# A change to a kernel

A Trainium2 kernel in raw Bass. Each change is traced through the code before it is run; then its result is given, and at the end why.

## The inputs

From the reference program:

~~~python
D_MODEL = 1024
BATCH = 1
SEQ = 256
DEPTH = 1
DEC_BATCH = 1
DEC_SEQ = 1024
PAST_LEN = 128
SSD_D_INNER = 1024
SSD_HEAD_DIM = 64
SSD_N_HEADS = SSD_D_INNER // SSD_HEAD_DIM
SSD_N_GROUPS = 2
SSD_D_STATE = 64
SSD_CONV = 5
SSD_CHUNK = 128
SSD_CONV_DIM = SSD_D_INNER + 2 * SSD_N_GROUPS * SSD_D_STATE
ATTN_HEADS = 8
ATTN_HEAD_DIM = 64
ATTN_V_DIM = 2 * ATTN_HEAD_DIM
ATTN_QK_WIDTH = ATTN_HEADS * 2 * ATTN_HEAD_DIM
ATTN_V_WIDTH = ATTN_HEADS * ATTN_V_DIM
Q_BLOCK = 128
REL_BUCKETS = 32
REL_MAX_DIST = 128
PEER_N_KEYS = 128
PEER_N_EXPERTS = PEER_N_KEYS * PEER_N_KEYS
PEER_HEADS = 8
PEER_D_KEY = 128
PEER_TOPK = 16
PEER_TOKEN_BLOCK = 128
IN_WIDTH = SSD_D_INNER + SSD_CONV_DIM + 2 * SSD_N_HEADS + 2 * ATTN_QK_WIDTH + ATTN_V_WIDTH + 2 * D_MODEL
EPS = 1e-6
kernel_name = "hybrid_ssd_diffattn_peer_encoder"
~~~

The reference program's inputs, by name, type and shape:

~~~text
x_prompt: float32 [1, 256, 1024]
x_sample: float32 [1, 1024, 1024]
rel_bias: float32 [32, 8]
norm1_gain: float32 [1, 1024]
w_in: float32 [1, 1024, 7456]
conv_w: float32 [1, 5, 1, 1280]
conv_b: float32 [1, 1280]
dt_bias_f: float32 [1, 16]
dt_bias_b: float32 [1, 16]
a_log_f: float32 [1, 16]
a_log_b: float32 [1, 16]
d_skip: float32 [1, 16]
ssd_norm_gain: float32 [1, 1024]
w_ssd_proj: float32 [1, 1024, 1024]
q_norm_gain: float32 [1, 64]
k_norm_gain: float32 [1, 64]
lambda_q1: float32 [1, 64]
lambda_k1: float32 [1, 64]
lambda_q2: float32 [1, 64]
lambda_k2: float32 [1, 64]
subln_gain: float32 [1, 128]
w_attn_proj: float32 [1, 1024, 1024]
w_out: float32 [1, 1024, 1024]
norm2_gain: float32 [1, 1024]
peer_w_q: float32 [1, 1024, 1024]
peer_sub_keys: float32 [1, 2, 128, 64]
peer_u: float32 [1, 16384, 1024]
peer_v: float32 [1, 16384, 1024]
~~~

## The kernel

This version passes the check below. Parts that the changes do not touch are left out, as marked.

~~~python
import math
from contextlib import ExitStack
import concourse.bass as bass
from concourse import mybir
F32 = mybir.dt.float32
U32 = mybir.dt.uint32
ALU = mybir.AluOpType
ACT = mybir.ActivationFunctionType
AX = mybir.AxisListType
P = 128
D = 1024
DC = D // P
PROMPT, SAMPLE = 256, 1024
T = PROMPT + SAMPLE
TB = T // P
SEQS = ((0, PROMPT), (PROMPT, SAMPLE))
SPANS = ((0, 512), (512, 512), (1024, 256))
EPS = 1e-6
SSD_HEADS, SSD_HD, STATE = 16, 64, 64
HEADS, HD = 8, 64
CONV = 5
CONV_TILES = 10
ROW_Z, ROW_XBC, ROW_Q, ROW_K, ROW_GS, ROW_GA = 0, 1024, 2304, 3328, 4352, 5376
PROJ_TILES = 50
# ... lines 25 to 32 left out
    def __init__(self, eng, sem, base=0):
        self.eng, self.sem, self.n = eng, sem, base
# ... lines 35 to 54 left out
def constants(nc, ctx):
    c = Consts(nc)
    c.ident = ctx.enter_context(nc.sbuf_tensor("ident", [P, P], F32))
    c.ones = ctx.enter_context(nc.sbuf_tensor("ones", [P, P], F32))
    c.exchange = ctx.enter_context(nc.sbuf_tensor("exchange", [P, P], F32))
    filled = ctx.enter_context(nc.semaphore("c_filled"))
    shaped = ctx.enter_context(nc.semaphore("c_shaped"))
    with nc.Block() as block:
        @block.gpsimd
        def _(pool):
            pool.memset(c.ones[:], 1.0).then_inc(filled, 1)
            pool.wait_ge(filled, 1)
            pool.affine_select(out=c.ident[:], in_=c.ones[:], compare_op=ALU.is_equal, fill=0.0, base=0,
                               pattern=[[-1, P]], channel_multiplier=1).then_inc(shaped, 1)
            pool.affine_select(out=c.exchange[:], in_=c.ones[:], compare_op=ALU.is_equal, fill=0.0, base=1 - P,
                               pattern=[[1, P]], channel_multiplier=1).then_inc(shaped, 1)
            pool.wait_ge(shaped, 2)
    return c
def project(nc, c, x, gain1, w_feat, w_v, w_dt, feat, v_tok, dt_tok):
    with ExitStack() as ctx:
        sb = lambda n, s, d=F32: ctx.enter_context(nc.sbuf_tensor(n, s, d))
        sem = c.semaphore
        FR = mybir.dt.float32r
        PASSES = ((0, 0), (0, 1), (1, 0))
        x_in = [sb(f"x_in{b}", [P, D]) for b in range(2)]
# ... lines 80 to 91 left out
        turned = [ctx.enter_context(nc.psum_tensor(f"turned{b}", [P, 4, P], F32)) for b in range(2)]
# ... lines 93 to 96 left out
        ms_done, x_scaled, x_turned = sem("p_ms_done"), sem("p_x_scaled"), sem("p_x_turned")
# ... lines 98 to 104 left out
        stored = [c.software_semaphore(f"p_stored{b}") for b in range(2)]
# ... lines 106 to 111 left out
        with nc.Block() as block:
# ... lines 113 to 238 left out
            def _(pe):
                def tile_part(s, b, half):
                    t0, tn = SPANS[s]
                    if s == 0 and half == 0:
                        pe.wait_ge(w_lo, b + 1)
                    if b == 0 and half == 0:
                        for q in range(2):
                            pe.wait_ge(x_lo[q], (t0 + tn) // P)
# ... lines 247 to 253 left out
                for n in range(TB):
# ... lines 255 to 257 left out
                    for q in range(2):
# ... lines 259 to 262 left out
                        last.then_inc(x_turned, 1)
# ... lines 264 to 293 left out
            def _(pool):
                def part_lo(piece, b, hi, lo):
                    pool.wait_ge(w_hi, piece + 1)
                    nc.gpsimd.tensor_tensor(lo, raw[b][:], hi.bitcast(F32), ALU.subtract).then_inc(w_lo, 1)
                def x_part_lo(n):
                    at = (slice(None), slice(0, 4), slice(n * P, (n + 1) * P))
                    pool.wait_ge(x_hi, 2 * n + 1)
                    nc.gpsimd.tensor_tensor(xn[1][at], xt[0][:], xn[0][at].bitcast(F32), ALU.subtract).then_inc(x_lo[0], 1)
# ... lines 302 to 309 left out
                nc.gpsimd.tensor_tensor(wdt[1][:], wdt_raw[:], wdt[0][:].bitcast(F32), ALU.subtract).then_inc(dt_lo, 1)
                def store(n, b, i):
                    pool.wait_ge(evacuated[b], i + 1)
                    pool.dma_start(feat[bass.ds(n * P, P), :], out[b][:]).then_inc(stored[b], 16)
# ... lines 314 to 335 left out
def ssd(nc, c, feat, dt_tok, conv_w, conv_b, vec32, d_col, gain, yn_feat):
    QUADS, C4 = 4, 4 * SSD_HD
    EB = 4
    PADW = 2 * (CONV - 1) + T
    CONVW = PADW - (CONV - 1)
    CONV_AT = ((0, 0, PROMPT), (PROMPT + 4, PROMPT, SAMPLE))
    steps = []
    for t0, n in SEQS:
# ... lines 344 to 367 stand in the diff
        a = sb("a", [P, TB, 32])
        ncs = sb("ncs", [P, 2, TB, 16])
        wst = sb("wst", [P, 2, TB, 16])
        dec = sb("dec", [P, TB, 16])
        xpad = [sb(f"xpad{j}", [P, PADW]) for j in range(2)]
        cacc = [sb(f"cacc{j}", [P, CONVW]) for j in range(2)]
        bT, cT = sb("bT", [P, T]), sb("cT", [P, T])
        b_tok = sb("b_tok", [P, TB, P])
# ... lines 376 to 410 stand in the diff
        z_done, dve_q = sem("s_z_done"), sem("s_dve_q")
        sq_done, sum_done, root_done = sem("s_sq_done"), sem("s_sum_done"), sem("s_root_done")
        norm_done, out_stored, sem_recip = sem("s_norm_done"), sem("s_out_stored"), sem("s_recip_done")
        ncs_f = ncs.rearrange("p d c h -> p d (c h)")
        wst_f = wst.rearrange("p d c h -> p d (c h)")
        row_b = ROW_XBC + D
        with nc.Block() as block:
            @block.sync
            def _(sp):
# ... lines 420 to 423 left out
                sp.dma_start(v32[:], vec32.unsqueeze(0).broadcast_to([P, 2, 32])).then_inc(small_in, 16)
                with nc.allow_non_contiguous_dma(reason="32 step sizes of a token"):
                    sp.dma_start(dt[:], dt_tok.rearrange("(c p) n -> p c n", p=P)).then_inc(small_in, 16)
                sp.wait_ge(masks, 1)
                for j in range(2):
                    for at, t0, n in CONV_AT:
                        sp.dma_start(xpad[j][:, at + 2:at + 2 + n],
                                     feat[row_b + j * P:row_b + (j + 1) * P, t0:t0 + n]).then_inc(bc_in, 16)
                def load_x(q, j):
                    for at, t0, n in CONV_AT:
                        row = ROW_XBC + (2 * q + j) * P
                        sp.dma_start(xpad[j][:, at + 2:at + 2 + n], feat[row:row + P, t0:t0 + n]).then_inc(x_in, 16)
# ... lines 436 to 442 stand in the diff
                sp.wait_ge(act_a, 3)
                for g in range(2):
                    for half in range(2):
                        sp.dma_start(cdup[64 * half:64 * half + 64, g, :], cT[64 * g:64 * g + 64, :]).then_inc(dup_in, 16)
                for j in range(2):
# ... lines 448 to 461 stand in the diff
                sp.wait_ge(out_stored, 8 * 16)
            @block.gpsimd
            def _(pool):
                for j in range(2):
# ... lines 466 to 471 stand in the diff
                    out=out[:], in_=in_[:], compare_op=op, fill=fill, base=0, pattern=[[l, P]], channel_multiplier=k)
                sel(upto, c.ones, ALU.is_ge, 0.0, 1, -1)
# ... lines 474 to 489 stand in the diff
                    weigh(0, k)
                for n in range(LAST):
                    q, ch = divmod(n, TB)
                    pool.wait_ge(ecs_done, n + 1)
                    nc.gpsimd.tensor_tensor(ecs[n % EB][:], ecs[n % EB][:],
                                            cdup[:, q // 2:q // 2 + 1, ch * P:(ch + 1) * P].broadcast_to([P, 4, P]),
# ... lines 496 to 500 left out
            def _(act):
                act.wait_ge(small_in, 96)
                act.wait_ge(dve_a, 2)
                for j, dst in enumerate((bT, cT)):
# ... lines 505 to 507 left out
                    ins.then_inc(act_a, 1)
                act.wait_ge(dve_a, 3)
                nc.scalar.activation(tmp[1][:], tmp[0][:], ACT.Abs).then_inc(act_a, 1)
                act.wait_ge(act_a, 3)
                nc.scalar.activation(tmp[1][:], tmp[1][:], ACT.Exp, scale=-1.0).then_inc(act_a, 1)
                nc.scalar.activation(acol[:], v32[:, 1, :], ACT.Exp).then_inc(act_a, 1)
                act.wait_ge(dve_a, 4)
                nc.scalar.activation(tmp[3][:], tmp[2][:], ACT.Ln).then_inc(act_a, 1)
                act.wait_ge(dve_a, 5)
# ... lines 517 to 526 stand in the diff
                    nc.scalar.activation(cbT[:, k // TB, k % TB, :], py[k % 2][:, 0:P], ACT.Copy).then_inc(act_a, 1)
                def silu_x(q):
                    for j in range(2):
                        act.wait_ge(conv_done, 2 * q + j + 1)
                        for at, t0, n in CONV_AT:
                            ins = nc.scalar.activation(xT[q % 2][j][:, t0:t0 + n], cacc[j][:, at:at + n], ACT.Silu,
# ... lines 533 to 580 stand in the diff
                        act.wait_ge(sum_done, k - 1)
# ... lines 582 to 588 stand in the diff
                pe.wait_ge(act_a, 1)
                for ch in range(TB):
                    if ch >= 2:
# ... lines 592 to 631 stand in the diff
                    if q:
                        pe.wait_ge(scanned, q * NS + k)
                    elif k >= 2:
                        pe.wait_ge(scanned, k - 1)
                    bank = state_bank[1] if q else state_bank[0][k % 2]
                    for d, ch in enumerate(steps[k]):
                        last = nc.tensor.matmul(bank[64 * d:64 * d + 64, :], b_tok[:, ch, 64 * g:64 * g + 64], xw[k % 2][d][:],
                                                start=True, stop=True)
                    last.then_inc(states_done, 1)
                def outputs(n):
                    q, ch = divmod(n, TB)
                    if ch == 0:
                        pe.wait_ge(scanned, (q + 1) * NS)
                    pe.wait_ge(m_done, n + 1)
                    pe.wait_ge(ce_done, n + 1)
                    if n >= 2:
# ... lines 648 to 660 stand in the diff
                    states(0, k)
# ... lines 662 to 675 stand in the diff
                for k in range(8):
# ... lines 677 to 684 stand in the diff
            def _(dve):
                pa = Chain(dve, dve_a)
                dve.wait_ge(small_in, 96)
                dve.wait_ge(bc_in, 64)
# ... lines 689 to 701 left out
                def tap(q, i):
                    j, k = divmod(i, CONV)
                    if k == 0:
                        dve.wait_ge(x_in, (q + 1) * 64)
                        if q:
                            dve.wait_ge(silu_done, 2 * (q - 1) + j + 1)
                        else:
                            dve.wait_ge(act_a, j + 1)
# ... lines 710 to 720 left out
                nc.vector.tensor_tensor(tf[0], dt[:], v32[:, 0:1, :].broadcast_to([P, TB, 32]), ALU.add).then_inc(dve_a, 1)
                dve.wait_ge(act_a, 4)
                nc.vector.tensor_scalar(tf[2], tf[1], 1.0, None, ALU.add).then_inc(dve_a, 1)
                dve.wait_ge(act_a, 6)
# ... lines 725 to 727 left out
                dq.link(nc.vector.tensor_tensor(tf[2], tf[2], dt[:], ALU.add))
                dq.link(nc.vector.tensor_tensor(tf[3], tf[3], dt[:], ALU.add))
                dq.link(nc.vector.reciprocal(tf[2], tf[2]))
                dq.link(nc.vector.tensor_tensor(tf[3], tf[3], tf[2], ALU.mult))
                dq.link(nc.vector.tensor_tensor(tf[3], tf[3], tf[1], ALU.mult))
                dq.link(nc.vector.tensor_scalar(tf[0], tf[0], 0.0, None, ALU.max))
                dq.link(nc.vector.tensor_tensor(dt[:], tf[3], tf[0], ALU.add))
# ... lines 735 to 740 stand in the diff
                dve.wait_ge(pe_a, TB + 2)
# ... lines 742 to 748 stand in the diff
                dve.wait_ge(act_a, 8)
                for d in range(2):
                    ins = nc.vector.tensor_tensor(wst[:, d], wst[:, d], dt[:, :, 16 * d:16 * d + 16], ALU.mult)
# ... lines 752 to 770 stand in the diff
                        dve.wait_ge(scanned, q * NS + k)
                    for d, ch in enumerate(steps[k]):
                        r = slice(64 * d, 64 * d + 64)
                        ins = nc.vector.tensor_tensor(h4(scan_t[r, :]), h4(prev[q % 2][r, ch, :]),
                                                      dec[r, ch, 4 * q:4 * q + 4].unsqueeze(2).broadcast_to([64, 4, 64]), ALU.mult)
                    dq.step(ins)
                def advance(q, k):
                    dq.settle()
                    dve.wait_ge(states_done, q * NS + k + 1)
                    bank = state_bank[1] if q else state_bank[0][k % 2]
                    for d, ch in enumerate((steps[k][0] + 1, steps[k][1] - 1)):
                        r = slice(64 * d, 64 * d + 64)
                        ins = nc.vector.tensor_tensor(prev[q % 2][r, ch, :], scan_t[r, :], bank[r, :], ALU.add)
                    ins.then_inc(scanned, 1)
# ... lines 785 to 791 stand in the diff
                def add_skip(n):
                    q, ch = divmod(n, TB)
                    dve.wait_ge(y_done, n + 1)
                    for j in range(2):
                        ins = nc.vector.scalar_tensor_tensor(
                            out=y_all[:, 2 * q + j, ch * P:(ch + 1) * P], in0=xT[q % 2][j][:, ch * P:(ch + 1) * P],
                            scalar=dcol[:, 2 * q + j:2 * q + j + 1], in1=py[n % 2][:, j * P:(j + 1) * P],
                            op0=ALU.mult, op1=ALU.add)
                    ins.then_inc(y_read, 1)
                def gate_quad(q):
# ... lines 802 to 821 stand in the diff
                    for qn, i in ahead(TAPS_AT, n):
                        if qn + 1 < QUADS:
                            tap(qn + 1, i)
                    for qn, k in scans[:1]:
                        advance(qn, k)
                    if 0 < n <= LAST:
# ... lines 828 to 832 left out
                    for qn, k in scans[1:]:
                        advance(qn, k)
                    if n % TB == 2 and n > TB:
                        gate_quad(n // TB - 1)
# ... lines 837 to 848 stand in the diff
                                                       in1=cacc[g][:, 0:T], op0=ALU.mult, op1=ALU.mult).then_inc(norm_done, 1)
def attention(nc, c, feat, v_tok, rel_bias, bucket_hot, q_gain, k_gain, lam_vecs, sub_gain, o_feat):
    LEFT = SAMPLE - P
    STRIP = LEFT + SAMPLE
    RT = 2 * SAMPLE
    blocks = []
    groups = []
    for t0, n in SEQS:
# ... lines 857 to 870 left out
    EB = 5
    LAG = 3
    POOLED = 640
    assert NB % EB == 0 and NG == 3
    with ExitStack() as ctx:
        sb = lambda n, s, d=F32: ctx.enter_context(nc.sbuf_tensor(n, s, d))
        ps = lambda n, s: ctx.enter_context(nc.psum_tensor(n, s, F32))
        sem = c.semaphore
# ... lines 879 to 883 left out
        ROWS = 32 * len(SPANS)
        half_one = sb("half_one", [P, 2 * ROWS - 2])
        col_one = sb("col_one", [P, 2 * ROWS - 1])
        FR = mybir.dt.float32r
# ... lines 888 to 914 left out
        sums = tr[0].rearrange("p a b -> p (a b)")[0:ROWS, :]
# ... lines 916 to 922 left out
        root_in, root_done, rinv_done = sem("a_root_in"), sem("a_root_done"), sem("a_rinv_done")
        rinv_hi, rinv_lo = sem("a_rinv_hi"), sem("a_rinv_lo")
        picked, spread, spread_read = sem("a_picked"), sem("a_spread"), sem("a_spread_read")
        sc_done = [sem(f"a_sc_done{m}") for m in range(2)]
        sc_read = [sem(f"a_sc_read{m}") for m in range(2)]
        nmx_done, exp_done, dve_q = sem("a_nmx_done"), sem("a_exp_done"), sem("a_dve_q")
# ... lines 929 to 935 left out
        with nc.Block() as block:
            @block.sync
            def _(sp):
                for dst, src in ((rel[:], rel_bias), (hot, bucket_hot), (qg[:], q_gain), (kg[:], k_gain), (sg_[:], sub_gain)):
                    sp.dma_start(dst, src).then_inc(small_in, 16)
                sp.dma_start(lamv[:], lam_vecs.unsqueeze(0).broadcast_to([P, 4, HD])).then_inc(small_in, 16)
                for j in range(4, 16):
                    sp.wait_ge(pre_sq, j - 3)
                    sp.dma_start(landing[j % 4], feat[ROW_Q + j * P:ROW_Q + (j + 1) * P, :]).then_inc(pre_in[j % 4], 16)
# ... lines 945 to 976 left out
            def _(pool):
# ... lines 978 to 988 left out
                for s in range(len(SPANS)):
                    pool.affine_select(out=by_half, in_=by_half, compare_op=ALU.not_equal, fill=1.0, base=-32 * s,
                                       pattern=[[-2, 16], [-1, 2], [0, 64]], channel_multiplier=1)
                    pool.affine_select(out=pick_o[:], in_=pick_o[:], compare_op=ALU.not_equal, fill=1.0, base=-32 * s,
                                       pattern=[[-1, HEADS], [0, P]], channel_multiplier=1).then_inc(pool_c, 1)
# ... lines 994 to 1013 left out
            def _(act):
# ... lines 1015 to 1038 left out
                def keep_output(g, h):
                    q0, qn = groups[g][0], groups[g][1]
# ... lines 1041 to 1049 left out
                def head(h, first=False):
# ... lines 1051 to 1090 left out
            def _(pe):
# ... lines 1092 to 1105 left out
                def spread_norms(h):
# ... lines 1107 to 1110 left out
                    for r in range(6):
                        t0, tn = SPANS[r % 3]
                        if r >= 4:
                            pe.wait_ge(spread_read, 6 * h + r - 3)
                        for j in range(2):
                            rows = slice(32 * (r % 3), 32 * (r % 3) + 32)
# ... lines 1117 to 1119 left out
                def scores(n, h):
                    q0, k0, keys = blocks[n][:3]
                    kn = min(512, keys)
                    for s in range(0, keys, 512):
                        for m in range(2):
                            rows = slice(64 * m, 64 * m + 64)
# ... lines 1126 to 1140 left out
                def values(g, h, part=0, parts=1):
                    _, qn, k0, keys = groups[g]
# ... lines 1143 to 1156 left out
                def head(h, first=False, more=True):
# ... lines 1158 to 1195 left out
                for r in range(3 * HEADS):
                    t0, tn = SPANS[r % 3]
                    if r >= 4:
                        pe.wait_ge(spread_read, 6 * HEADS + r - 3)
                    for j in range(2):
                        rows = slice(32 * (r % 3), 32 * (r % 3) + 32)
# ... lines 1202 to 1205 left out
            def _(dve):
# ... lines 1207 to 1223 left out
                def normalise(h):
# ... lines 1225 to 1229 left out
                    for r in range(6):
                        t0, tn = SPANS[r % 3]
# ... lines 1232 to 1301 left out
    FR = mybir.dt.float32r
# ... lines 1303 to 1305 left out
        sb = lambda n, s, d=F32: ctx.enter_context(nc.sbuf_tensor(n, s, d))
        sem = c.semaphore
# ... lines 1308 to 1444 left out
        sb = lambda n, s, d=F32: ctx.enter_context(nc.sbuf_tensor(n, s, d))
        ps = lambda n, s: ctx.enter_context(nc.psum_tensor(n, s, F32))
        sem = c.semaphore
# ... lines 1448 to 1479 left out
        x_in = [sem(f"r_x_in{b}") for b in range(2)]
# ... lines 1481 to 1488 left out
        shift_done, exp_done, turned, kept, stored = (sem(f"r_{n}") for n in ("shift_done", "exp_done", "turned", "kept", "stored"))
# ... lines 1490 to 1582 left out
                def keep_turned(n):
                    act.wait_ge(turned, n + 1)
                    nc.scalar.activation(out[:, :, n * P:(n + 1) * P], turn_ps[:, 0:3, :], ACT.Copy).then_inc(kept, 1)
# ... lines 1586 to 1805 left out
def spread_gates(nc, c, routed, gates):
# ... lines 1807 to 1810 left out
    ROWS = 3
# ... lines 1812 to 1816 left out
        sb = lambda n, s, d=F32: ctx.enter_context(nc.sbuf_tensor(n, s, d))
        sem = c.semaphore
# ... lines 1819 to 1822 left out
        first = [sb(f"g_first{b}", [P, GRP, KEYS]) for b in range(RING)]
# ... lines 1824 to 1950 left out
def experts(nc, c, xn2_feat, h_tok, hn_tok, gates, gain2_row, expert_tok, gate_tok, u_exp, v_exp, u_rows, y):
    FR = mybir.dt.float32r
    PAIRS = KEYS // 2
    SPAN = ((0, TD // 2), (TD // 2, TD // 2))
# ... lines 1955 to 1957 left out
    HELD = 4
    ORING = 4
    OT, RT = 2 * DB, 2 * (DB - 1)
    NEAR = DB
    RB = 2 * GB
# ... lines 1963 to 1965 left out
    ring = lambda t: t if t < 2 * HELD else t - 2
    bank = lambda t, odd: (RT * odd + ring(t)) % ORING
    assert 2 * RT % ORING == 0 and RB % GB == 0 and TURN % 2 == 0
    with ExitStack() as ctx:
        sb = lambda n, s, d=F32: ctx.enter_context(nc.sbuf_tensor(n, s, d))
        ps = lambda n, s: ctx.enter_context(nc.psum_tensor(n, s, F32))
        sem = c.semaphore
# ... lines 1973 to 1980 left out
        row = [sb(f"e_row{m}", [P, D]) for m in range(RB)]
# ... lines 1982 to 1989 left out
        x_in = [sem(f"e_x_in{k}") for k in range(DC)]
# ... lines 1991 to 2029 left out
                def ahead(p, first=False, more=True):
                    sp.wait_ge(u_lo, 2 * p + 2)
                    load_u(2 * p + 3, 1)
                    if not first:
                        sp.wait_ge(v_lo, 2 * p + 1)
                        load_v(2 * p + 1)
                    sp.wait_ge(v_lo, 2 * p + 2)
                    load_v(2 * p + 2)
                    sp.wait_ge(wt_done, NQ * p + 3)
                    load_g(2 * p + 2, 0)
                    if more:
                        sp.wait_ge(u_lo, 2 * p + 3)
                        load_u(2 * p + 4, 0)
                    sp.wait_ge(wt_done, NQ * p + 4)
                    load_g(2 * p + 3, 1)
# ... lines 2045 to 2342 left out
def encoder_block(nc, a, y):
    def scratch(name, shape):
        return nc.dram_tensor(name, shape, F32, kind="Internal").ap()
    feat = scratch("feat_dram", (PROJ_TILES * P, T))
# ... lines 2347 to 2352 left out
    with ExitStack() as ctx:
        expert_tok = ctx.enter_context(nc.sbuf_tensor("expert_tok", [P, GB, KEYS], U32))
        gate_tok = ctx.enter_context(nc.sbuf_tensor("gate_tok", [P, GB, KEYS], F32))
        with ExitStack() as front:
# ... lines 2357 to 2364 left out
            with nc.sbuf_tensor("xn2", [P, DC, T], F32) as xn2, nc.sbuf_tensor("wo", [P, DC, D], F32) as wo:
# ... lines 2366 to 2380 left out
    first = (0, 1, 2, 3, 4, 5, 6, 7, 8, 12, 16, 23, 32, 46, 64, 91)
# ... lines 2382 to 2433 left out
~~~

## The check

Each version is built for the chip and then run in the instruction-level simulator with its race detector on. The run must end, and the outputs must be finite and agree with the reference within bounds. A version can fail by a data race, a semaphore race, a deadlock, NaN or inf, wrong values, a read of memory that it has not written, or a refusal by the build. The simulator fills memory that was never written with NaN and refuses most reads of bytes that still belong to an earlier tile.

## Change 1, to the kernel above

~~~diff
--- before.py
+++ after.py
@@ -344,24 +344,28 @@
         lo, hi = t0 // P, (t0 + n) // P
         steps += [(lo + j, hi - 1 - j) for j in range(hi - lo - 1)]
     NS = len(steps)
-    EARLY = (2, 5)
     TURN_ORDER = [0, 1]
     for j in range(4):
         TURN_ORDER += [2 + j, TB - 1 - j]
     LAST = QUADS * TB
-    SILU_AT = 3
-    TURNS_AT = {4 + j: (2 * j, 2 * j + 1) for j in range(TB // 2)}
+    SILU_AT, SILU_Z_AT = 3, 7
+    UNITS = TB // 2
+    TURNS_AT = {4 + j: (j,) for j in range(UNITS)}
     TAPS_AT = {4: (0,), 5: (1,), 6: (2,), 7: (3,), 8: (4,), 9: (5,), 10: (6,), 11: (7, 8), 12: (9,)}
     STEPS_AT = {5: (0,), 6: (1,), 7: (2,), 8: (3,), 9: (4, 5), 10: (6,), 11: (7,)}
     def ahead(table, n):
         q, at = divmod(n, TB)
         return [(q + 1, i) for i in table.get(at, ())] + [(q, i) for i in table.get(at + TB, ()) if q]
+    FR = mybir.dt.float32r
     with ExitStack() as ctx:
         sb = lambda n, s, d=F32: ctx.enter_context(nc.sbuf_tensor(n, s, d))
         ps = lambda n, s: ctx.enter_context(nc.psum_tensor(n, s, F32))
         sem = c.semaphore
         upto, since = sb("upto", [P, P]), sb("since", [P, P])
-        neg = [sb(f"neg{d}", [P, P]) for d in range(2)]
+        neg = [sb(f"neg{d}", [P, P], FR) for d in range(2)]
+        ident_r = sb("ident_r", [P, P], FR)
+        pick_r = sb("pick_r", [P, 2 * TB], FR)
+        rows = sb("rows", [P, 4, 512], FR)
         cw, cb = sb("cw", [P, CONV_TILES, CONV]), sb("cb", [P, CONV_TILES])
         dcol, gcol = sb("dcol", [P, 8]), sb("gcol", [P, 8])
         dt = sb("dt", [P, TB, 32])
@@ -376,35 +380,42 @@
         cdup = sb("cdup", [P, 2, T])
         cbT = sb("cbT", [P, 2, TB, P])
         xT = [[sb(f"xT{j}", [P, T]) for j in range(2)], [bT, cT]]
-        zT = [[sb(f"zT{b}{j}", [P, T]) for j in range(2)] for b in range(2)]
+        zT = [sb(f"zT{j}", [P, T]) for j in range(2)]
         x_tok = [sb(f"x_tok{b}", [P, TB, C4]) for b in range(2)]
         xw = [[sb(f"xw{j}{d}", [P, C4]) for d in range(2)] for j in range(2)]
         after, before, zero = (t[:, 0:P] for t in (xw[0][0], xw[0][1], xw[1][0]))
+        neg_f = [t[:, P:2 * P] for t in (xw[0][0], xw[0][1])]
+        pick_f = xw[1][0][:, P:P + 2 * TB]
         spare = x_tok[1].rearrange("p a b -> p (a b)")
         tmp = [spare[:, 320 * j:320 * (j + 1)].rearrange("p (a b) -> p a b", b=32) for j in range(4)]
         acol = spare[:, 1280:1312]
         v32 = spare[:, 1312:1376].rearrange("p (a b) -> p a b", b=32)
         prev = [sb(f"prev{b}", [P, TB, C4]) for b in range(2)]
         scan_t = sb("scan_t", [P, C4])
-        e = [[sb(f"e{b}{d}", [P, 4, P]) for d in range(2)] for b in range(EB)]
+        e_all = sb("e_all", [P, 2 * EB, 4, P])
+        e = [[e_all[:, 2 * b + d] for d in range(2)] for b in range(EB)]
+        a_set = e_all.rearrange("p (d q) h m -> p d (q h) m", d=2)
         ecs = [sb(f"ecs{b}", [P, 4, P]) for b in range(EB)]
         y_all = sb("y_all", [P, 8, T])
-        seg = [[ps(f"seg{b}{d}", [P, 4, P]) for d in range(2)] for b in range(2)]
-        pcs = [ps(f"pcs{b}", [P, 4, P]) for b in range(2)]
+        seg = ps("seg", [P, 4, 512])
+        turn_bank = [ps(f"turn_bank{b}", [P, 512]) for b in range(2)]
         py = [ps(f"py{b}", [P, 512]) for b in range(2)]
-        sg = [seg[0][0], seg[0][1], seg[1][0], seg[1][1]]
-        sums = seg
-        turn_bank = [t.rearrange("p a b -> p (a b)")[:, 0:C4] for t in sg], pcs[0].rearrange('p a b -> p (a b)')[:, 0:C4]
-        state_bank = [t[:, 0:C4] for t in py], pcs[1].rearrange('p a b -> p (a b)')[:, 0:C4]
+        state_bank = [t[:, 0:C4] for t in py], turn_bank[1][:, 0:C4]
+        first = [seg[:, j, :] for j in range(4)] + [t[:] for t in turn_bank]
+        ring = [seg[:, j, :] for j in range(3)]
+        plain = seg[:, 3, :]
+        place = {ch: i for i, ch in enumerate(TURN_ORDER)}
         small_in, bc_in = sem("s_small_in"), sem("s_bc_in")
         masks = sem("s_masks")
         dve_a, act_a, pe_a = sem("s_dve_a"), sem("s_act_a"), sem("s_pe_a")
         dup_in = sem("s_dup_in")
-        x_in, z_in = sem("s_x_in"), [sem(f"s_z_in{b}") for b in range(2)]
+        x_in, z_in = sem("s_x_in"), sem("s_z_in")
         quad_done, conv_done, silu_done = sem("s_quad_done"), sem("s_conv_done"), sem("s_silu_done")
         x_turned, x_tok_done = sem("s_x_turned"), sem("s_x_tok_done")
         xw_done, states_done, scanned = sem("s_xw_done"), sem("s_states_done"), sem("s_scanned")
         masked, exp_done = sem("s_masked"), sem("s_exp_done")
+        a_spread, row_sums = sem("s_a_spread"), sem("s_row_sums")
+        row_hi, row_lo = sem("s_row_hi"), sem("s_row_lo")
         cs_done, ecs_done, ce_done = sem("s_cs_done"), sem("s_ecs_done"), sem("s_ce_done")
         m_done, y_done, y_read = sem("s_m_done"), sem("s_y_done"), sem("s_y_read")
         conv_step, wst_ready = sem("s_conv_step"), sem("s_wst_ready")
@@ -436,7 +447,7 @@
                 def load_z(q):
                     for j in range(2):
                         row = ROW_Z + (2 * q + j) * P
-                        sp.dma_start(zT[q % 2][j][:], feat[row:row + P, :]).then_inc(z_in[q % 2], 16)
+                        sp.dma_start(zT[j][:], feat[row:row + P, :]).then_inc(z_in, 16)
                 for j in range(2):
                     sp.wait_ge(dve_a, j + 1)
                     load_x(0, j)
@@ -448,14 +459,14 @@
                     sp.wait_ge(conv_done, j + 1)
                     load_x(1, j)
                 load_z(0)
-                load_z(1)
                 for q in range(2, QUADS):
                     for j in range(2):
                         sp.wait_ge(conv_done, 2 * (q - 1) + j + 1)
                         load_x(q, j)
-                for q in range(2, QUADS):
                     sp.wait_ge(quad_done, q - 1)
-                    load_z(q)
+                    load_z(q - 1)
+                sp.wait_ge(quad_done, QUADS - 1)
+                load_z(QUADS - 1)
                 for k in range(8):
                     sp.wait_ge(norm_done, k + 1)
                     sp.dma_start(yn_feat[k * P:(k + 1) * P, :], y_all[:, k, :]).then_inc(out_stored, 16)
@@ -466,6 +477,7 @@
                     pool.memset(xpad[j][:], 0.0)
                 for b in range(2):
                     pool.memset(prev[b][:], 0.0)
+                pool.memset(pick_f[:], 0.0)
                 pool.memset(zero[:], 0.0).then_inc(masks, 1)
                 pool.wait_ge(masks, 1)
                 sel = lambda out, in_, op, fill, l, k: pool.affine_select(
@@ -474,16 +486,27 @@
                 sel(since, c.ones, ALU.is_ge, 0.0, -1, 1)
                 sel(after, c.ones, ALU.is_gt, 0.0, -1, 1)
                 sel(before, c.ones, ALU.is_gt, 0.0, 1, -1)
-                sel(neg[0], zero, ALU.is_ge, -1e30, 1, -1)
-                sel(neg[1], zero, ALU.is_ge, -1e30, -1, 1).then_inc(masks, 1)
+                sel(neg_f[0], zero, ALU.is_ge, -1e30, 1, -1)
+                sel(neg_f[1], zero, ALU.is_ge, -1e30, -1, 1).then_inc(masks, 1)
+                picks = pick_f.rearrange("p (d c) -> p d c", d=2)
+                for j in range(2):
+                    pool.affine_select(out=picks, in_=picks, compare_op=ALU.not_equal, fill=1.0, base=-64 * j,
+                                       pattern=[[-32, 2], [-1, TB]], channel_multiplier=1).then_inc(masks, 1)
+                    pool.wait_ge(masks, 3 + j)
+                pool.memset(e_all[:], 0.0).then_inc(masks, 1)
+                for d in range(2):
+                    nc.gpsimd.tensor_copy(neg[d][:], neg_f[d])
+                nc.gpsimd.tensor_copy(ident_r[:], c.ident[:])
+                nc.gpsimd.tensor_copy(pick_r[:], pick_f).then_inc(masks, 1)
+                pool.wait_ge(masks, 6)
                 pool.wait_ge(wst_ready, 1)
                 def weigh(q, k):
-                    pool.wait_ge(x_tok_done, q * TB + min(2 * (k + 1), TB))
+                    pool.wait_ge(x_tok_done, q * UNITS + min(k + 1, UNITS))
                     if q * NS + k >= 2:
                         pool.wait_ge(states_done, q * NS + k - 1)
                     for d, ch in enumerate(steps[k]):
                         ins = nc.gpsimd.tensor_tensor(
-                            xw[k % 2][d].rearrange("p (h e) -> p h e", h=4), x_tok[q % 2][:, ch, :].rearrange("p (h e) -> p h e", h=4),
+                            xw[k % 2][d].rearrange("p (h e) -> p h e", h=4), x_tok[q % 2][:, place[ch], :].rearrange("p (h e) -> p h e", h=4),
                             wst[:, d, ch, 4 * q:4 * q + 4].unsqueeze(2).broadcast_to([P, 4, 64]), ALU.mult)
                     ins.then_inc(xw_done, 1)
                 for k in range(NS):
@@ -517,10 +540,10 @@
                 nc.scalar.activation(tmp[1][:], tmp[2][:], ACT.Ln).then_inc(act_a, 1)
                 act.wait_ge(pe_a, TB + 6)
                 for d in range(2):
-                    nc.scalar.activation(wst_f[:, d, :], seg[1][d].rearrange("p a b -> p (a b)")[:, 0:160], ACT.Exp)
+                    nc.scalar.activation(wst_f[:, d, :], first[2 + d][:, 0:160], ACT.Exp)
                 for d in range(2):
                     ins = nc.scalar.activation(dec[64 * d:64 * d + 64].rearrange("p c h -> p (c h)"),
-                                               pcs[d].rearrange("p a b -> p (a b)")[64 * d:64 * d + 64, 0:160], ACT.Exp)
+                                               first[4 + d][64 * d:64 * d + 64, 0:160], ACT.Exp)
                 ins.then_inc(act_a, 1)
                 for k in range(2 * TB):
                     act.wait_ge(pe_a, TB + 6 + k + 1)
@@ -533,48 +556,46 @@
                                                        bias=cb[:, 2 * q + j:2 * q + j + 1])
                         ins.then_inc(silu_done, 1)
                 def silu_z(q):
-                    act.wait_ge(z_in[q % 2], (q // 2 + 1) * 32)
+                    act.wait_ge(z_in, (q + 1) * 32)
                     for j in range(2):
-                        ins = nc.scalar.activation(zT[q % 2][j][:], zT[q % 2][j][:], ACT.Silu)
+                        ins = nc.scalar.activation(zT[j][:], zT[j][:], ACT.Silu)
                     ins.then_inc(z_done, 1)
-                def keep_turned(q, i):
-                    act.wait_ge(x_turned, q * TB + i + 1)
-                    bank = turn_bank[0][i % 4] if q == 0 else turn_bank[1]
-                    nc.scalar.activation(x_tok[q % 2][:, TURN_ORDER[i], :], bank, ACT.Copy).then_inc(x_tok_done, 1)
+                def keep_turned(q, u):
+                    act.wait_ge(x_turned, q * UNITS + u + 1)
+                    bank = turn_bank[u % 2] if q == 0 else turn_bank[0]
+                    nc.scalar.activation(x_tok[q % 2][:, 2 * u:2 * u + 2, :].rearrange("p a b -> p (a b)"), bank[:],
+                                         ACT.Copy).then_inc(x_tok_done, 1)
                 def exp_sums(n):
                     act.wait_ge(cs_done, n + 1)
                     if n >= EB:
                         act.wait_ge(y_done, n - EB + 1)
-                    for d in range(2):
-                        r = slice(64 * d, 64 * d + 64)
-                        ins = nc.scalar.activation(ecs[n % EB][r], sums[n % 2][d][r], ACT.Exp)
-                    ins.then_inc(ecs_done, 1)
+                    nc.scalar.activation(ecs[n % EB].rearrange("p a b -> p (a b)"), plain, ACT.Exp).then_inc(ecs_done, 1)
                 def exp_decays(n):
                     q, ch = divmod(n, TB)
-                    act.wait_ge(masked, n + 1)
                     for d in range(2):
+                        act.wait_ge(masked, 2 * n + d + 1)
                         for h in range(4):
-                            ins = nc.scalar.activation(e[n % EB][d][:, h, :], e[n % EB][d][:, h, :], ACT.Exp,
+                            ins = nc.scalar.activation(e[n % EB][d][:, h, :], ring[(2 * n + d) % 3][:, h * P:(h + 1) * P], ACT.Exp,
                                                        bias=ncs[:, d, ch, 4 * q + h:4 * q + h + 1])
-                    ins.then_inc(exp_done, 1)
+                        ins.then_inc(exp_done, 1)
+                act.wait_ge(row_sums, 1)
+                nc.scalar.activation(rows[:], seg[:], ACT.Copy).then_inc(row_hi, 1)
                 silu_x(0)
-                for i in range(TB):
-                    keep_turned(0, i)
+                for u in range(UNITS):
+                    keep_turned(0, u)
                 for n in range(LAST):
                     q, at = divmod(n, TB)
                     exp_sums(n)
-                    if n:
-                        exp_decays(n - 1)
-                    if at == SILU_AT:
+                    exp_decays(n)
+                    if at == SILU_Z_AT:
                         silu_z(q)
-                        if q + 1 < QUADS:
-                            act.wait_ge(y_read, q * TB)
-                            silu_x(q + 1)
-                    for qn, i in ahead(TURNS_AT, n):
+                    if at == SILU_AT and q + 1 < QUADS:
+                        act.wait_ge(y_read, q * TB)
+                        silu_x(q + 1)
+                    for qn, u in ahead(TURNS_AT, n):
                         if qn < QUADS:
                             act.wait_ge(y_done, (qn - 1) * TB)
-                            keep_turned(qn, i)
-                exp_decays(LAST - 1)
+                            keep_turned(qn, u)
                 act.wait_ge(quad_done, QUADS)
                 for k in range(8):
                     if k >= 2:
@@ -582,7 +603,7 @@
                     nc.scalar.activation(xT[0][k % 2][:], y_all[:, k, :], ACT.Square).then_inc(sq_done, 1)
                 for g in range(2):
                     act.wait_ge(root_done, 2 * g + 1)
-                    nc.scalar.activation(zT[0][g][:], zT[0][g][:], ACT.Sqrt).then_inc(root_done, 1)
+                    nc.scalar.activation(zT[g][:], zT[g][:], ACT.Sqrt).then_inc(root_done, 1)
             @block.tensor
             def _(pe):
                 pe.wait_ge(masks, 2)
@@ -592,40 +613,56 @@
                         pe.wait_ge(dve_a, 5 + ch - 1)
                     nc.tensor.transpose(py[ch % 2][:, 0:P], bT[:, ch * P:(ch + 1) * P], c.ident[:]).then_inc(pe_a, 1)
                 pe.wait_ge(dve_a, 5 + TB)
-                for bank, m, d in ((seg[0][0], upto, 0), (seg[0][1], since, 1), (seg[1][0], after, 0),
-                                   (seg[1][1], before, 1), (pcs[0], c.ones, 0), (pcs[1], c.ones, 1)):
-                    nc.tensor.matmul(bank.rearrange("p a b -> p (a b)")[:, 0:160], m[:],
+                for bank, m, d in zip(first, (upto, since, after, before, c.ones, c.ones), (0, 1, 0, 1, 0, 1)):
+                    nc.tensor.matmul(bank[:, 0:160], m[:],
                                      a[:, :, 16 * d:16 * d + 16], start=True, stop=True).then_inc(pe_a, 1)
                 pe.wait_ge(act_a, 2)
                 for k in range(2 * TB):
                     g, ch = k // TB, k % TB
-                    rows = slice(64 * g, 64 * g + 64)
+                    half = slice(64 * g, 64 * g + 64)
                     if k >= 2:
                         pe.wait_ge(act_a, 8 + k - 1)
-                    nc.tensor.matmul(py[k % 2][:, 0:P], bT[rows, ch * P:(ch + 1) * P], cT[rows, ch * P:(ch + 1) * P],
+                    nc.tensor.matmul(py[k % 2][:, 0:P], bT[half, ch * P:(ch + 1) * P], cT[half, ch * P:(ch + 1) * P],
                                      start=True, stop=True).then_inc(pe_a, 1)
+                    if k == 1:
+                        pe.wait_ge(a_spread, 1)
+                        pe.wait_ge(dve_a, 5 + TB + 2)
+                        pe.wait_ge(act_a, 8)
+                    if 1 <= k <= 16:
+                        head = k - 1
+                        for d, m in enumerate((upto, since)):
+                            last = nc.tensor.matmul(seg[:, head // 4, head % 4 * P:(head % 4 + 1) * P], a_set[:, d, head, :], m[:],
+                                                    start=(d == 0), stop=(d == 1))
+                        if head == 15:
+                            last.then_inc(row_sums, 1)
                 pe.wait_ge(act_a, 8 + 2 * TB)
                 pe.wait_ge(dve_a, 5 + TB + 3)
-                def turn_x(q, i):
-                    ch = TURN_ORDER[i]
-                    if q == 0 and i >= 4:
-                        pe.wait_ge(x_tok_done, i - 3)
+                def turn_x(q, u):
+                    if q == 0 and u >= 2:
+                        pe.wait_ge(x_tok_done, u - 1)
                     if q:
-                        pe.wait_ge(x_tok_done, q * TB + i)
-                    bank = turn_bank[0][i % 4] if q == 0 else turn_bank[1]
-                    for j in range(2):
-                        last = nc.tensor.transpose(bank[:, j * P:(j + 1) * P], xT[q % 2][j][:, ch * P:(ch + 1) * P], c.ident[:])
+                        pe.wait_ge(x_tok_done, q * UNITS + u)
+                    bank = turn_bank[u % 2] if q == 0 else turn_bank[0]
+                    for i, ch in enumerate(TURN_ORDER[2 * u:2 * u + 2]):
+                        for j in range(2):
+                            last = nc.tensor.transpose(bank[:, (2 * i + j) * P:(2 * i + j + 1) * P],
+                                                       xT[q % 2][j][:, ch * P:(ch + 1) * P], c.ident[:])
                     last.then_inc(x_turned, 1)
                 def cumulate(n):
                     q, ch = divmod(n, TB)
-                    if n >= 2:
-                        pe.wait_ge(masked, n - 1)
-                    for d, m in enumerate((upto, since)):
-                        for h in range(4):
-                            at = 16 * d + 4 * q + h
-                            last = nc.tensor.matmul(sums[n % 2][d][:, h, :], a[:, ch, at:at + 1].broadcast_to([P, P]), m[:],
-                                                    start=True, stop=True)
-                    last.then_inc(cs_done, 1)
+                    if n:
+                        pe.wait_ge(ecs_done, n)
+                    nc.tensor.matmul(plain[0:64, :], pick_r[:, ch:ch + 1].broadcast_to([P, 64]), rows[:, q, :], start=True, stop=True)
+                    nc.tensor.matmul(plain[64:P, :], pick_r[:, TB + ch:TB + ch + 1].bitcast(F32).broadcast_to([P, 64]),
+                                     rows[:, q, :].bitcast(F32), start=True, stop=True).then_inc(cs_done, 1)
+                    for d in range(2):
+                        at = 2 * n + d
+                        if at >= 3:
+                            pe.wait_ge(exp_done, at - 2)
+                        one = pick_r[:, d * TB + ch:d * TB + ch + 1]
+                        nc.tensor.matmul(ring[at % 3], one.broadcast_to([P, P]), rows[:, q, :], start=True, stop=False)
+                        nc.tensor.matmul(ring[at % 3].rearrange("p (a b) -> p a b", a=4), ident_r[:],
+                                         neg[d][:].unsqueeze(1).broadcast_to([P, 4, P]), start=False, stop=True).then_inc(masked, 1)
                 def states(q, k):
                     g = q // 2
                     pe.wait_ge(xw_done, q * NS + k + 1)
@@ -648,13 +685,14 @@
                         pe.wait_ge(y_read, n - 1)
                     for h in range(4):
                         o = py[n % 2][64 * (h % 2):64 * (h % 2) + 64, (h // 2) * P:(h // 2 + 1) * P]
-                        nc.tensor.matmul(o, x_tok[q % 2][:, ch, h * 64:(h + 1) * 64], e[n % EB][0][:, h, :], start=True, stop=False)
+                        nc.tensor.matmul(o, x_tok[q % 2][:, place[ch], h * 64:(h + 1) * 64], e[n % EB][0][:, h, :], start=True, stop=False)
                         last = nc.tensor.matmul(o, prev[q % 2][:, ch, h * 64:(h + 1) * 64], ecs[n % EB][:, h, :], start=False, stop=True)
                     last.then_inc(y_done, 1)
                 pe.wait_ge(silu_done, 2)
-                for i in range(TB):
-                    turn_x(0, i)
-                pe.wait_ge(x_tok_done, TB)
+                for u in range(UNITS):
+                    turn_x(0, u)
+                pe.wait_ge(masks, 6)
+                pe.wait_ge(row_lo, 1)
                 for n in range(2):
                     cumulate(n)
                 for k in range(NS):
@@ -662,14 +700,12 @@
                 for n in range(2, LAST + 3):
                     if n < LAST:
                         cumulate(n)
-                    turns = [(qn, i) for qn, i in ahead(TURNS_AT, n) if qn < QUADS]
-                    for qn, i in turns[:1]:
-                        pe.wait_ge(silu_done, 2 * (qn + 1))
-                        turn_x(qn, i)
+                    for qn, u in ahead(TURNS_AT, n):
+                        if qn < QUADS:
+                            pe.wait_ge(silu_done, 2 * (qn + 1))
+                            turn_x(qn, u)
                     if n >= 3:
                         outputs(n - 3)
-                    for qn, i in turns[1:]:
-                        turn_x(qn, i)
                     for qn, k in ahead(STEPS_AT, n):
                         if qn < QUADS:
                             states(qn, k)
@@ -677,8 +713,7 @@
                     g = k // 4
                     pe.wait_ge(sq_done, k + 1)
                     for s, (t0, tn) in enumerate(SPANS):
-                        bank = (seg[0][0], seg[0][1], seg[1][0], seg[1][1], pcs[0], pcs[1])[3 * g + s]
-                        last = nc.tensor.matmul(bank.rearrange("p a b -> p (a b)")[:, 0:tn], c.ones[:], xT[0][k % 2][:, t0:t0 + tn],
+                        last = nc.tensor.matmul(first[3 * g + s][:, 0:tn], c.ones[:], xT[0][k % 2][:, t0:t0 + tn],
                                                 start=(k % 4 == 0), stop=(k % 4 == 3))
                     last.then_inc(sum_done, 1)
             @block.vector
@@ -735,6 +770,13 @@
                 dq.link(nc.vector.tensor_tensor(a[:], dt[:], acol[:].unsqueeze(1).broadcast_to([P, TB, 32]), ALU.mult))
                 nc.vector.tensor_scalar(tf[2], dt[:], 2e-38, None, ALU.max)
                 nc.vector.tensor_scalar(a[:], a[:], -1.0, None, ALU.mult).then_inc(dve_a, 1)
+                dve.wait_ge(masks, 5)
+                dve.wait_ge(dve_a, 5)
+                for d in range(2):
+                    for j in range(2):
+                        ins = nc.vector.tensor_copy(a_set[:, d, :, 64 * j + 32 * d:64 * j + 32 * d + TB],
+                                                    a[:, :, 16 * d:16 * d + 16].rearrange("p c h -> p h c"))
+                ins.then_inc(a_spread, 1)
                 for ch in range(TB):
                     dve.wait_ge(pe_a, ch + 1)
                     nc.vector.tensor_copy(b_tok[:, ch, :], py[ch % 2][:, 0:P]).then_inc(dve_a, 1)
@@ -742,7 +784,7 @@
                 dve.wait_ge(act_a, 7)
                 for d in range(2):
                     nc.vector.scalar_tensor_tensor(
-                        out=ncs[:, d], in0=seg[0][d].rearrange("p a b -> p (a b)")[:, 0:160].rearrange("p (c h) -> p c h", h=16),
+                        out=ncs[:, d], in0=first[d][:, 0:160].rearrange("p (c h) -> p c h", h=16),
                         scalar=-1.0, in1=tmp[1][:, :, 16 * d:16 * d + 16], op0=ALU.mult, op1=ALU.add).then_inc(dve_a, 1)
                 for i in range(CONV):
                     tap(0, i)
@@ -752,19 +794,13 @@
                 ins.then_inc(dve_a, 1)
                 for i in range(CONV, 2 * CONV):
                     tap(0, i)
+                dve.wait_ge(row_hi, 1)
+                nc.vector.tensor_tensor(rows[64:P], seg[64:P], rows[64:P].bitcast(F32), ALU.subtract).then_inc(row_lo, 1)
                 dve.wait_ge(dup_in, 64)
                 dve.wait_ge(act_a, 8 + 2 * TB)
                 pa.n = 5 + TB + 3
                 pa.settle()
                 dve.nop().then_inc(wst_ready, 1)
-                def add_mask(n):
-                    dve.wait_ge(ecs_done, n + 1)
-                    if n >= EB:
-                        dve.wait_ge(y_done, n - EB + 1)
-                    for d in range(2):
-                        ins = nc.vector.tensor_tensor(e[n % EB][d][:], sums[n % 2][d][:],
-                                                      neg[d][:].unsqueeze(1).broadcast_to([P, 4, P]), ALU.add)
-                    ins.then_inc(masked, 1)
                 h4 = lambda ap: ap.rearrange("p (h e) -> p h e", h=4)
                 def decay(q, k):
                     if q * NS + k:
@@ -785,7 +821,7 @@
                 def matrix(n):
                     q, ch = divmod(n, TB)
                     m = e[n % EB][0][:]
-                    dve.wait_ge(exp_done, n + 1)
+                    dve.wait_ge(exp_done, 2 * n + 2)
                     dq.link(nc.vector.tensor_tensor(m, m, e[n % EB][1][:], ALU.add))
                     nc.vector.tensor_tensor(m, m, cbT[:, q // 2:q // 2 + 1, ch, :].broadcast_to([P, 4, P]),
                                             ALU.mult).then_inc(m_done, 1)
@@ -802,20 +838,16 @@
                     dve.wait_ge(y_read, (q + 1) * TB)
                     dve.wait_ge(z_done, q + 1)
                     for j in range(2):
-                        ins = nc.vector.tensor_tensor(y_all[:, 2 * q + j, :], y_all[:, 2 * q + j, :], zT[q % 2][j][:], ALU.mult)
+                        ins = nc.vector.tensor_tensor(y_all[:, 2 * q + j, :], y_all[:, 2 * q + j, :], zT[j][:], ALU.mult)
                     ins.then_inc(quad_done, 1)
                 for k in range(NS):
                     decay(0, k)
                     tap(1, k)
                     advance(0, k)
-                    if k in EARLY:
-                        add_mask(EARLY.index(k))
                 tap(1, NS)
                 tap(1, NS + 1)
                 assert NS + 2 == 2 * CONV
                 for n in range(LAST + 3):
-                    if len(EARLY) <= n < LAST:
-                        add_mask(n)
                     scans = [(qn, k) for qn, k in ahead(STEPS_AT, n) if qn < QUADS]
                     for qn, k in scans[:1]:
                         decay(qn, k)
@@ -837,12 +869,11 @@
                 for g in range(2):
                     dve.wait_ge(sum_done, 4 * g + 4)
                     for s, (t0, tn) in enumerate(SPANS):
-                        bank = (seg[0][0], seg[0][1], seg[1][0], seg[1][1], pcs[0], pcs[1])[3 * g + s]
-                        ins = nc.vector.tensor_scalar(zT[0][g][:, t0:t0 + tn], bank.rearrange("p a b -> p (a b)")[:, 0:tn],
+                        ins = nc.vector.tensor_scalar(zT[g][:, t0:t0 + tn], first[3 * g + s][:, 0:tn],
                                                       1.0 / 512, EPS, ALU.mult, ALU.add)
                     ins.then_inc(root_done, 1)
                     dve.wait_ge(root_done, 2 * g + 2)
-                    nc.vector.reciprocal(cacc[g][:, 0:T], zT[0][g][:]).then_inc(sem_recip, 1)
+                    nc.vector.reciprocal(cacc[g][:, 0:T], zT[g][:]).then_inc(sem_recip, 1)
                     dve.wait_ge(sem_recip, g + 1)
                     for k in range(4 * g, 4 * g + 4):
                         nc.vector.scalar_tensor_tensor(out=y_all[:, k, :], in0=y_all[:, k, :], scalar=gcol[:, k:k + 1],
~~~

### Trace

1. Hunks in order.
- Tables: `EARLY` goes; `TURNS_AT` now gives one unit (two chunks) per trip; `SILU_Z_AT` = 7.
- Buffers: `neg`, `ident_r`, `pick_r`, `rows` are float32r; `zT` is single; `e_all` is one tensor with the view `a_set`; PSUM is `seg` (4 banks), `turn_bank` (2), `py` (2).
- Semaphores: one `z_in`; `a_spread`, `row_sums`, `row_hi`, `row_lo` are new.
- SP: z loads are interleaved with x loads.
- Pool: `pick_f`, the `e_all` memset, float32r copies, `masks` up to 6, `weigh` by unit and `place`.
- ACT: `rows` copy, one-shot `exp_sums`, `exp_decays` from PSUM, `silu_z` moved.
- PE: `seg` sums, unit turns, a new `cumulate`, `place` in `outputs`.
- DVE: `a_set` copies, low part of `rows`, `add_mask` removed, `matrix` waits `2 * n + 2`.

2. Space. PSUM is 4+2+2 = 8 banks, exactly full. SBUF loses two `[P, T]` tiles (10240 bytes per partition) and gains 8192 (`rows`), 512 (`ident_r`) and 80 (`pick_r`). `neg` and `e` keep their size. Net shrinkage.

3. Pool masks. `pick_f` is `xw[1][0][:, 128:148]`, beside `zero` in columns 0..127; `neg_f` takes columns 128..255 of `xw[0][0]` and `xw[0][1]`. Does anything overlap? C4 = 256, so no. `pick_f`'s memset precedes the memset that gives masks 1. The selects give 2 (`neg_f[1]`), 3 and 4, with waits for 3 and 4; the `e_all` memset gives 5, the last copy 6. The copies of `neg_f` start after 4, hence after 2. `weigh` overwrites `xw` only after `pool.wait_ge(masks, 6)` and `wst_ready`, and `wst_ready` follows act_a 28, hence the matmuls that read `after` and `before`. All increments come from Pool in order, so each threshold has one meaning.

4. What do the picks select? The fill is 1 where p = 64j + 32d + c. Thus column d*10+c has ones at rows 32d+c and 64+32d+c. `a_set` columns 64j+32d..+10 hold `a` of direction d, and the rest is zero from the memset: `dve.wait_ge(masks, 5)` and `dve.wait_ge(dve_a, 5)` stand before the copies. The view `(d q) h` has d = 2, q = 4 because 2*EB = 8, giving 16 heads. Shapes [P,16,10] match on both sides.

5. `seg` sums on PE. At k = 1 PE waits `a_spread` 1, dve_a 17 (both `ncs` reads of `first[0]`, `first[1]`) and act_a 8 (`wst` and `dec` reads of `first[2..5]`). Heads 0..15 run at k = 1..16 of 20. Each head opens with start and closes before the next start, so clearing the bank's bits loses no data, as the Trainium skill says only bits are cleared. The d = 0 and d = 1 matmuls fill disjoint rows, the other contribution being zero. No cycle: `ncs` needs pe_a 12 and act_a 7, and act_a 8 needs pe_a 16, all issued before k = 1.

6. `rows`. ACT waits `row_sums`, copies four banks, 2048 elements, under ACT's 4K PSUM limit. DVE waits `row_hi` and writes `rows[64:P]` = seg − hi, with one PSUM input. Rows 64+x of `seg` equal rows x, so a pick adds hi and lo. PE waits `row_lo` and masks 6 before `cumulate(0)`. Can DVE's `row_hi` wait deadlock? ACT reaches the copy before `silu_x(0)`, which alone needs the taps. No cycle.

7. `cumulate` for n = 0: `plain[0:64]` gets forward row 0, `plain[64:P]` backward row 0 in fp32; the two cover different quadrants. Slots 0, 1 hold sum plus mask. n = 1: waits ecs_done 1; at = 2 has a free slot; at = 3 (slot 0) waits exp_done 1. n = 20: at = 40, 41 wait exp_done 38, 39, meaning units 0..37 and 0..38; slots 1, 2 were last used by 37, 38. n = 39: at = 79 (slot 1) waits 77, so unit 76 (slot 1) is done. The mask is 0 or −1e30 through an identity, finite in products with zero.

8. `exp_decays(n)` writes `e[n % 4]`. Was the earlier reader finished? For n >= 4, `exp_sums(n)` on the same queue has waited `y_done` n−3, covering `outputs(n-4)`, which itself follows `m_done`, so the DVE read of `e[..][1]` is covered too. For n < 4 the previous contents are `a_set`, and ACT has waited `row_sums`. `matrix(n)` at 2n+2 gets both halves. `e_all` needs no other removed wait.

9. Does the pipeline close? PE trip n needs ACT's first half of `exp_decays(n-1)`; that needs y_done n−4, while PE trip n−1 has given n−3. At n = 4 the turn waits silu_done 4 from ACT's trip 3, needing y_read 0 and conv_done 4 from DVE's scan loop. At n = 14, y_read 10 needs `outputs(9)` in PE trip 12. PE trip 18 waits x_tok_done 9, from ACT trip 17, which first runs `silu_z(1)` needing quad_done 1, DVE trip 12. All earlier; no cycle in printed lines. The unprinted bodies around `matrix`, `add_skip` and Pool's later `weigh` calls are not judged.

10. Turns. Units are (0,1), (2,9), (3,8), (4,7), (5,6). Step k uses unit k for k up to 4, and `weigh` waits `min(k + 1, 5)`. Column (2i+j)*128 of the bank equals `x_tok` slot i, column j*128, so `place[ch]` is consistent in `weigh` and `outputs`. For q = 0, u >= 2 waits x_tok_done u−1, matching two banks. For q >= 1, bank 0 waits q*5+u. `turn_bank[1]` becomes the state bank only after xw_done 9, which rests on x_tok_done 6.

11. z and x loads. SP: x(2) after conv_done 3, 4; z(1) after quad_done 1; x(3) after conv_done 5, 6; z(2), z(3) after quad_done 2, 3. Is x(3) now too late? `tap(3, 0)` runs at DVE n = 14 while `gate_quad(0)` runs at n = 12, before it. `silu_z` at n = 7, 17, 27, 37 meets loads freed at n = 12, 22, 32. `z_in` counts 32 per load, and the next load starts only after the gate consumed the last one, so no foreign increment fills a wait.

12. The tail. `first[3g+s]` covers six banks; PE waits `sq_done`, after ACT's `quad_done` 4, so ring, turn and state readers are finished. `zT[g]` is rewritten by DVE after its own last gate.

13. Operand legality. Float32r operands are all written under that dtype by Pool, ACT or DVE; the one float32r output below the full width starts at partition 0, and the upper half uses fp32 bitcasts. Zero-step float32r stationary operands are the least certain form; the Trainium skill does not say they are barred.

14. Weighing: no printed line leaves a fault. The riskiest new access is `exp_decays` writing `e` over `a_set` and reading the three-bank ring, closed by `act.wait_ge(row_sums, 1)` and `pe.wait_ge(exp_done, at - 2)`. The forecast is a pass, with a residual chance of a refusal over a float32r operand.

Verdict before the run: it passes the check (chance of passing: 82 in 100).

### Result

The version passed the check. It also gave the right result on a Trainium2 chip.

## Why change 1 passed

A near version failed with a data race:

~~~text
RaceCondition: Single-core race (core 0)
WRITE(xw00) without proper synchronization with prior op READ(xw00) which is Pool instruction #164, but this WRITE is only synchronized with Pool instructions through #163.
Prior Instruction I-2048 :  PL TensorCopy out=[dt.float32r@neg0_set:[[128, 128], [1, 128]]] in=[dt.float32@xw00_set+128:[[256, 128], [1, 128]]] 
Current Instruction I-2054 :  PL TensorTensor wait:S[s_x_tok_done]>=1 out=[dt.float32@xw00_set:[[256, 128], [1, 256]]] in=[dt.float32@x_tok0_set:[[2560, 128], [1, 256]], dt.float32@wst_set:[[320, 128], [1, 4], [0, 64]]] op=AluOpType.mult 
~~~

From that version to this one:

~~~diff
--- before.py
+++ after.py
@@ -499,4 +499,5 @@
                 nc.gpsimd.tensor_copy(ident_r[:], c.ident[:])
                 nc.gpsimd.tensor_copy(pick_r[:], pick_f).then_inc(masks, 1)
+                pool.wait_ge(masks, 6)
                 pool.wait_ge(wst_ready, 1)
                 def weigh(q, k):
~~~

The easiest place to break is the reuse of `xw`. Its upper columns hold `neg_f` and `pick_f`, which Pool copies into `neg` and `pick_r`; `weigh(0, k)` then overwrites `xw` on the same queue. The last of those copies raises `masks` to 6, and `pool.wait_ge(masks, 6)` stands before `wst_ready` and the first `weigh`.

The near version lacks only that wait. Its message names the pair: TensorCopy reading `xw00_set+128` (#164) and the TensorTensor writing `xw00_set`, ordered only through #163. Likely #163 is the `e_all` memset that gives 5: DVE waits `masks` 5 and then raises `wst_ready`. PE's own `masks` 6 wait comes after its turns, so `x_tok_done` 1 does not carry it.

The deciding rule comes from the message: for this pair the detector did not accept Pool's program order without a semaphore. The GPSIMD page says a core starts the next instruction when its own share is done; both operands start at partition 0 over 128 partitions, so each core would touch only its own rows. Harm on a chip is therefore unlikely, but no chip run of the near version is shown. Before change 1 the last Pool read of this scratch ended at `masks` 2, which `pe.wait_ge(masks, 2)` carried on towards `wst_ready`.

The trace in hindsight. The forecast was right. Step 3 decided it: it quoted `pool.wait_ge(masks, 6)` as what `weigh` waits for, though step 14 ranked the `exp_decays` write as riskier. Step 9 is false at "PE trip 18 waits x_tok_done 9": `turn_x(2, 4)` waits 2*5+4 = 14, and 9 belongs to trip 8. The conclusion stands, because ACT trip 17 runs `keep_turned(2, 3)`, which gives 14. Step 9 is also loose in taking conv_done 4 "from DVE's scan loop": that loop runs only taps 0 to 7 of quad 1, and the last tap, `tap(1, NS + 1)`, comes just after it, still before DVE's trips, so nothing changes. Step 9 left unjudged the unprinted bodies around `matrix`, `add_skip` and later `weigh` calls; the run showed no deadlock there. Step 13's doubt about zero-step float32r stationary operands is settled: the build accepted them and the chip result was right.

To carry over. To carry on from this case: when a change makes Pool copy out of scratch that a later Pool instruction overwrites, check that Pool is ordered after the last copy, by a wait or an explicit drain of its own, or by a semaphore from an engine whose waits reach that copy's increment; a semaphore relayed through another engine covers Pool's work only as far as that engine had waited for it, directly or through others.
